# A change to a kernel

A Trainium2 kernel in raw Bass. Each change is traced through the code before it is run; then its result is given, and at the end why.

## The inputs

From the reference program:

~~~python
D_MODEL = 2048
BATCH = 1
SEQ = 256
DEPTH = 1
DEC_BATCH = 8
DEC_SEQ = 1
PAST_LEN = 2048
PAGE_SIZE = 128
N_META = 16
S5_WIDTH = D_MODEL // 2
S5_GROUP_CH = 16
S5_GROUPS = S5_WIDTH // S5_GROUP_CH
S5_STATE = 64
HG_WIDTH = D_MODEL - S5_WIDTH
HG_HEAD_DIM = 128
HG_HEADS = HG_WIDTH // HG_HEAD_DIM
HG_CHUNK = 64
IN_WIDTH = S5_WIDTH + 4 * HG_WIDTH
N_EXPERT_GROUPS = 4
EXPERTS_PER_GROUP = 8
N_EXPERTS = N_EXPERT_GROUPS * EXPERTS_PER_GROUP
EXPERT_TOP_K = 2
EXPERT_HIDDEN = D_MODEL // 4
EPS = 1e-6
kernel_name = "hymba_s5_hgrn2_hmoe_step"
~~~

The reference program's inputs, by name, type and shape:

~~~text
x_prompt: float32 [1, 256, 2048]
x_sample: float32 [8, 1, 2048]
state_s5_re: float32 [1, 8, 64, 64]
state_s5_im: float32 [1, 8, 64, 64]
state_hgrn: float32 [1, 8, 8, 128, 128]
meta_tokens: float32 [16, 2048]
norm_mix: float32 [1, 2048]
w_in: float32 [1, 2048, 5120]
s5_A_re: float32 [1, 64, 64]
s5_A_im: float32 [1, 64, 64]
s5_log_step: float32 [1, 64]
s5_B_re: float32 [1, 64, 64, 16]
s5_B_im: float32 [1, 64, 64, 16]
s5_C_re: float32 [1, 64, 16, 64]
s5_C_im: float32 [1, 64, 16, 64]
s5_D: float32 [1, 1024]
s5_w_glu: float32 [1, 1024, 1024]
s5_b_glu: float32 [1, 1024]
s5_out_gain: float32 [1, 1024]
hg_lb_logits: float32 [2, 1024]
hg_out_gain: float32 [1, 1024]
w_out: float32 [1, 2048, 2048]
norm_ffn: float32 [1, 2048]
w_coarse: float32 [1, 2048, 4]
b_coarse: float32 [1, 4]
w_fine: float32 [1, 2048, 32]
b_fine: float32 [1, 32]
w_gate: float32 [1, 32, 2048, 512]
w_up: float32 [1, 32, 2048, 512]
w_down: float32 [1, 32, 512, 2048]
norm_final: float32 [2048]
~~~

## The kernel

This version passes the check below. Parts that the changes do not touch are left out, as marked.

~~~python
import math
from contextlib import ExitStack
import concourse.bass as bass
from concourse import mybir
F32 = mybir.dt.float32
I32 = mybir.dt.int32
U32 = mybir.dt.uint32
U8 = mybir.dt.uint8
ALU = mybir.AluOpType
ACT = mybir.ActivationFunctionType
AX = mybir.AxisListType
P = 128
# ... lines 13 to 22 left out
    def add(self, ins):
        ins.then_inc(self.sem, 1)
        self.n += 1
    def settle(self):
        self.eng.wait_ge(self.sem, self.n)
    def link(self, ins):
        self.add(ins)
        self.settle()
def hymba_step(nc, t):
    SEQ, D = t["x_prompt"].shape[1:]
    NS = t["x_sample"].shape[0]
    NM = t["meta_tokens"].shape[0]
    TP = NM + SEQ
    T = TP + NS
    TT = [P, P, T - 2 * P]
    KD = D // P
    G5, P5, C5 = t["s5_B_re"].shape[1:]
    W5 = G5 * C5
    N5 = W5 // P
    NJ = G5 * P5 // P
    HG = t["hg_out_gain"].shape[1]
    NH = HG // P
    NE, _, FH = t["w_gate"].shape[1:]
# ... lines 46 to 48 left out
    CB = 256
    CAP = 64
    ROUNDS = -(-T // CAP)
    LAST = TP - 2 * P
    assert D == 2 * W5 == 2 * HG and NE % 2 == 0 and T <= 3 * P and NS == NH and TT[2] == LAST + NS
    ctx = ExitStack()
    with ctx:
        def sb(name, shape, dt=F32):
            return ctx.enter_context(nc.sbuf_tensor(name, shape, dt))
# ... lines 58 to 60 left out
        ring = sb("ring", [P, 6, SLOT])
        AR_N = 5 * N5 * T + KD * T + 2 * 33 * NJ + 8536
        arena = sb("arena", [P, AR_N])
        ident = sb("ident", [P, P])
        ones = sb("ones", [P, P])
        upper = sb("upper", [P, P])
        vecs = sb("vecs", [P, 80])
        sc5 = sb("sc5", [P, 6, NJ])
        masks = sb("masks", [P, 8, P], U8)
        eps_col = sb("eps_col", [P, 1])
# ... lines 71 to 77 stand in the diff
                self.base, self.at = base, at
            def __call__(self, *shape):
                n = math.prod(shape)
                v = self.base[:, self.at:self.at + n]
                self.at += n
                if len(shape) > 1:
                    names = "abcd"[:len(shape)]
                    v = v.rearrange(f"p ({' '.join(names)}) -> p {' '.join(names)}",
                                    **{n_: s for n_, s in zip(names, shape)})
                return v
        upair = ring[:, 4:6, :].rearrange("p a n -> p (a n)")
        c = Carver(arena, 0)
        uT, gT = c(N5, T), c(NH, T)
        gT_at, x1_at = N5 * T, c.at
        qT, GT, kT = c(NH, T), c(NH, T), c(NH, T)
        xnT_at = c.at
        xnT = c(KD, T)
        tab_at = c.at
        turn_table = c(2, NJ, 33)
        rest_at = c.at
        c = Carver(arena, rest_at)
# ... lines 99 to 105 stand in the diff
        Craw, CP = [c(N5, P5), c(N5, P5)], [c(N5, 2, P5), c(N5, 2, P5)]
        Btmp = [c(NJ, C5), c(NJ, C5)]
        assert c.at == rest_at + 7168
        Zs, fin = c(2, NS, NJ), c(2, 1 + NS, NJ)
# ... lines 110 to 112 left out
        LW = [TP if b <= 8 else 2 * P for b in LV]
        LO = [sum(LW[:i]) for i in range(len(LV))]
        c = Carver(arena, rest_at)
        QK = [c(sum(LW)), c(sum(LW))]
        att, qG, kG = ([c(TP), c(TP)] for _ in range(3))
        kGt, Sst = ([c(3, P), c(3, P)] for _ in range(2))
        assert c.at <= rest_at + 7168
# ... lines 120 to 126 stand in the diff
        xraw = Carver(arena, x1_at)(3, D)
        c = Carver(upair, 0)
        v_tok = c(3, HG)
        mat_at = c.at
        BT, CT = [c(N5, P), c(N5, P)], [c(N5, P), c(N5, P)]
        v_part = c(4, CB)
        assert c.at <= 2 * SLOT
# ... lines 134 to 139 stand in the diff
        ang_r, ang_n, ang_cos, ang_sin = (c(NJ, 33) for _ in range(4))
        z_tmp = [c(NS, NJ), c(NS, NJ)]
        assert c.at <= 2 * SLOT
        c = Carver(arena, tab_at)
        iI, iJ, iX, iota_i = (c(P).bitcast(I32) for _ in range(4))
        mX, mG, mL = c(P), c(P), c(P)
        c = Carver(arena, x1_at)
        x1, wr = c(3, D), c(KD, NG + NE)
        assert c.at <= xnT_at
        xn2T = Carver(arena, xnT_at)(KD, T)
# ... lines 150 to 153 left out
        _, xg0, xg1 = c(D), c(D), c(D)
# ... lines 155 to 177 left out
        gmax, fmax = sb("gmax", [P, 3, 8]), sb("fmax", [P, 3, 8])
        gidx, fidx = sb("gidx", [P, 3, 8], U32), sb("fidx", [P, 3, 8], U32)
        extra_i = sb("extra_i", [P, 1], I32)
        idx_tok = [sb(f"idx_tok{i}", [CAP, 1], U32) for i in range(2)]
        idx_dst = [sb(f"idx_dst{i}", [CAP, 1], U32) for i in range(2)]
# ... lines 183 to 188 stand in the diff
            return [sem(n) for n in names.split()]
        x_loaded, vec_loaded, s5_loaded, wr_loaded = sems("x_loaded vec_loaded s5_loaded wr_loaded")
        slot_loaded = [sem(f"slot_loaded{i}") for i in range(6)]
        pool_consts, dve_consts, act_step, dve_step, pool_step = sems("pool_consts dve_consts act_step dve_step pool_step")
        x_rms, xn_made, xt_done, xt_copied, vec_t, vec_copied = sems("x_rms xn_made xt_done xt_copied vec_t vec_copied")
        lb_in, lb_exp = sems("lb_in lb_exp")
        s5_exp_in, s5_exp, s5_sin_in, s5_sin, s5r_ready = sems("s5_exp_in s5_exp s5_sin_in s5_sin s5r_ready")
        par_t, par_copied, ang_ready, table_ready = sems("par_t par_copied ang_ready table_ready")
        mat_ready, mat_t, mat_copied = sems("mat_ready mat_t mat_copied")
        proj_done, proj_read, v_summed, g_done, g_read, silu_done = sems(
            "proj_done proj_read v_summed g_done g_read silu_done")
        bu_done, bu_read, turn_ready, turn_used = sems("bu_done bu_read turn_ready turn_used")
        h_ready, h_used, y_done, y5_ready, fin_copied = sems("h_ready h_used y_done y5_ready fin_copied")
        gelu_done, k_ready, lnf_done, G_ready = sems("gelu_done k_ready lnf_done G_ready")
        diff_ready, exp_ready, qk_ready, att_done, att_read = sems("diff_ready exp_ready qk_ready att_done att_read")
        kgt_done, kgt_copied, st_done, st_ready, o_done, o_copied = sems("kgt_done kgt_copied st_done st_ready o_done o_copied")
# ... lines 205 to 211 stand in the diff
        x_again, out_done, x1_ready = sems("x_again out_done x1_ready")
        r_rms, r_rstd, xn2_ready, xn2_stored, xt2_done, xt2_copied = sems(
            "r_rms r_rstd xn2_ready xn2_stored xt2_done xt2_copied")
        logit_done, sm_in, sm_exp, route_ready, rank_done, lists_ready = sems(
            "logit_done sm_in sm_exp route_ready rank_done lists_ready")
        oh_ready, list_done, idx_ready, tr_done, xgT_ready, wait_carried = sems(
            "oh_ready list_done idx_ready tr_done xgT_ready wait_carried")
        gathered, scattered = ([sem(f"{n}{i}") for i in range(2)] for n in ("gathered", "scattered"))
        gate_up_done, act_ready, h_made, hT_done, hT_ready, down_done, rows_ready, rows_free = sems(
            "gate_up_done act_ready h_made hT_done hT_ready down_done rows_ready rows_free")
        moe_done, gfin_loaded, ysum_done, f_rms, out_ready, out_stored = sems(
            "moe_done gfin_loaded ysum_done f_rms out_ready out_stored")
        yrow_loaded = [sem(f"yrow_loaded{i}") for i in range(2)]
        PART_AT = {"u": 0, "q": W5, "f": W5 + HG, "v": W5 + 2 * HG, "g": W5 + 3 * HG}
        NB = W5 // CB
        STEPS = [(part, m) for part in "ufqv" for m in range(NB)]
        NW, NO = len(STEPS), D // CB
        PRE_SLOTS = 4
        HEAD_BLOCKS = [("g", 0, 2), ("glu", 0, 4), ("g", 1, 4), ("g", 2, 6), ("glu", 1, 8), ("g", 3, 8)]
        G_BLOCK = [NW + i for i, blk in enumerate(HEAD_BLOCKS) if blk[0] == "g"]
        GLU_BLOCK = [NW + i for i, blk in enumerate(HEAD_BLOCKS) if blk[0] == "glu"]
        OUT_AT = NW + len(HEAD_BLOCKS)
# ... lines 234 to 246 stand in the diff
        G_TILE = NJ - NH
        assert STEP_OF[G_TILE] > LN_STEP
        def token_rows(tile):
# ... lines 250 to 254 left out
            return [(0, prompt[2 * P - NM:SEQ]), (LAST, sample)]
# ... lines 256 to 268 left out
        def _(sp):
            def load_gate_up(e, q):
                w = t["w_gate"] if q % 2 == 0 else t["w_up"]
                half = D // 2
# ... lines 273 to 275 left out
            def load_down(e, s):
                half = FH // 2
# ... lines 278 to 280 left out
            def pre_load(n):
                last = n - PRE_SLOTS
                if last >= OUT_AT:
                    sp.wait_ge(out_done, 2 * (last - OUT_AT + 1))
                elif last >= NW:
                    kind, _, used = HEAD_BLOCKS[last - NW]
                    sp.wait_ge(g_done if kind == "g" else glu_done, used)
                elif last >= 0:
                    sp.wait_ge(proj_done, 2 * (last + 1))
# ... lines 290 to 301 left out
            for tile in range(3):
                for at, rows in token_rows(tile):
                    sp.dma_start(xraw[at:at + rows.shape[0], tile, :], rows).then_inc(x_loaded, 16)
            for n in range(NW + PRE_SLOTS):
                pre_load(n)
            def load_S0(b):
                if b >= 3:
                    sp.wait_ge(os_done, b - 2)
                    sp.wait_ge(S0_stored[b % 3], 16 * (b // 3))
                else:
# ... lines 312 to 321 stand in the diff
                if b + 3 < NS:
                    load_S0(b + 3)
                for n in {0: (20,), 2: (22,), 3: (21,), 4: (23,)}.get(b, ()):
                    pre_load(n)
            sp.wait_ge(yT_ready, 2)
            for tile in range(3):
                for at, rows in token_rows(tile):
                    sp.dma_start(x1[at:at + rows.shape[0], tile, :], rows).then_inc(x_again, 16)
            sp.dma_start(wr[:, :, 0:NG], t["w_coarse"][0].rearrange("(k p) n -> p k n", p=P)).then_inc(wr_loaded, 16)
            sp.dma_start(wr[:, :, NG:NG + NE], t["w_fine"][0].rearrange("(k p) n -> p k n", p=P)).then_inc(wr_loaded, 16)
            for n in range(OUT_AT + 2, NPRE):
                pre_load(n)
            for b in range(2):
                sp.wait_ge(S0_stored[b], 16 * len(range(b, NS, 3)))
            for s in (4, 5):
                load_down(0, s)
            for q in range(4):
                sp.wait_ge(out_done, 2 * (NO - 3 + q))
                load_gate_up(0, q)
            def round_loads(R):
                with sp.Fori(1 if is_first(R) else 0, NE) as e:
                    x = e + R * NE
                    for q in range(4):
                        sp.wait_ge(gate_up_done, x * 2 + (q // 2 - 1))
                        load_gate_up(e, q)
                    for s in (4, 5):
                        sp.wait_ge(down_done, x * 2 + (s - 5))
                        load_down(e, s)
            run_rounds(sp, round_loads)
            sp.wait_ge(moe_done, 1)
            sp.dma_start(gfin, t["norm_final"].rearrange("(a n) -> a n", a=1).broadcast_to([P, D])).then_inc(gfin_loaded, 16)
            for tile in range(3):
                if tile == 2:
                    sp.wait_ge(ysum_done, 1)
# ... lines 356 to 360 left out
            for tile in range(3):
                sp.wait_ge(out_ready, tile + 1)
                if tile == 0:
                    sp.dma_start(y[0:P - NM, :], x1[NM:P, 0, :]).then_inc(out_stored, 16)
                elif tile == 1:
                    sp.dma_start(y[P - NM:2 * P - NM, :], x1[:, 1, :]).then_inc(out_stored, 16)
                else:
                    sp.dma_start(y[2 * P - NM:SEQ, :], x1[0:LAST, 2, :]).then_inc(out_stored, 16)
                    sp.dma_start(t["y_sample"][:, 0, :], x1[LAST:LAST + NS, 2, :]).then_inc(out_stored, 16)
            sp.wait_ge(out_stored, 64)
            for b in range(3):
                sp.wait_ge(S0_stored[b], 16 * len(range(b, NS, 3)))
            for b in range(2):
                sp.wait_ge(st_stored[b], 16 * NH // 2)
        @block.scalar
        def _(act):
            for name, at in (("norm_mix", V_MIX), ("norm_ffn", V_FFN), ("s5_D", V_D), ("s5_b_glu", V_BGLU),
                             ("s5_out_gain", V_G5), ("hg_lb_logits", V_LB0), ("hg_out_gain", V_GH)):
                rows = t[name].rearrange("a (k p) -> (a k) p", p=P)
                act.dma_start(vrow[at:at + rows.shape[0], :], rows).then_inc(vec_loaded, 16)
# ... lines 381 to 383 left out
            for z, name in enumerate(("state_s5_re", "state_s5_im")):
                src = t[name][0].rearrange("(h b) (j g) p -> h b j (g p)", g=2, h=2)
                for half in range(2):
                    act.dma_start(h0row[:, z, half, :], src[half].rearrange("b j n -> (b j) n")).then_inc(s5_loaded, 16)
# ... lines 388 to 390 left out
            act.dma_start(bias36[:, 0:NG], t["b_coarse"].broadcast_to([P, NG])).then_inc(wr_loaded, 16)
            act.dma_start(bias36[:, NG:NG + NE], t["b_fine"].broadcast_to([P, NE])).then_inc(wr_loaded, 16)
            step = Chain(act, act_step)
            def token_rms(src, scratch, signal):
# ... lines 395 to 398 left out
                for tile in range(3):
                    n = TT[tile]
                    s = token_stats[0:n, tile:tile + 1]
                    nc.scalar.activation(s, s, ACT.Sqrt, bias=eps_col[0:n, :], scale=1.0 / D).then_inc(signal, 1)
# ... lines 403 to 409 left out
            act.wait_ge(lb_in, 1)
            nc.scalar.activation(lb_tmp[:, 0:2, :], lb_tmp[:, 0:2, :], ACT.Exp).then_inc(lb_exp, 1)
# ... lines 412 to 420 stand in the diff
                act.wait_ge(proj_done, unit + 1)
                bank, i = PB[unit % 4], 2 * m + b
                if part == "u":
                    ins = nc.scalar.activation(uT[:, i, :], bank[:, 0:T], ACT.Copy)
                elif part == "f":
                    ins = nc.scalar.activation(GT[:, i, :], bank[:, 0:T], ACT.Sigmoid)
                elif part == "q":
                    ins = nc.scalar.activation(qT[:, i, :], bank[:, 0:T], ACT.Copy, scale=float(P) ** -0.5)
                elif b == 0:
                    ins = nc.scalar.activation(v_tok[:, 0:2, m * CB:(m + 1) * CB],
                                               bank[:, 0:2 * CB].rearrange("p (a n) -> p a n", a=2), ACT.Copy)
                else:
                    if m:
                        act.wait_ge(v_summed, m)
                    for a in range(4):
                        ins = nc.scalar.activation(v_part[0:TT[2], a, :], bank[32 * a:32 * a + TT[2], 0:CB], ACT.Copy)
# ... lines 437 to 453 stand in the diff
            keep_last(NJ - 1)
            act.wait_ge(y5_ready, N5)
            nc.scalar.activation(uT, uT, ACT.Gelu_apprx_tanh).then_inc(gelu_done, 1)
            def keep_g(i):
                act.wait_ge(g_done, i + 1)
                nc.scalar.activation(gT[:, i, :], PB[2][:, 0:T], ACT.Copy).then_inc(g_read, 1)
            def exponents(h):
# ... lines 461 to 467 left out
                nc.scalar.activation(qG[b], GT[:, h, 0:TP], ACT.Exp)
                nc.scalar.activation(chunk_decay[b][:, :], GT[:, h, 2 * P - 1:TP:LAST], ACT.Exp)
                for c0, n in CHUNKS:
                    ins = nc.scalar.activation(kG[b][:, c0:c0 + n], GT[:, h, c0:c0 + n], ACT.Exp,
                                               bias=GT[:, h, c0 + n - 1:c0 + n], scale=-1.0)
                ins.then_inc(exp_ready, 1)
            keep_g(0)
            act.wait_ge(fin_copied, NJ)
# ... lines 476 to 487 stand in the diff
                act.wait_ge(o_done, h + 1)
                nc.scalar.activation(kT[:, h, 0:TP], PB[6][:, 0:TP], ACT.Copy).then_inc(o_copied, 1)
            act.wait_ge(g_read, NH)
            nc.scalar.activation(gT, gT, ACT.Silu).then_inc(silu_done, 1)
            act.wait_ge(y5g_ready, 1)
            nc.scalar.activation(sgT, uT, ACT.Square).then_inc(sq_ready, 1)
            act.wait_ge(samp_copied, 1)
            act.wait_ge(o_copied, NH)
            nc.scalar.activation(qT, kT, ACT.Square).then_inc(sq_ready, 1)
            act.wait_ge(ss_done, 1)
            nc.scalar.activation(rms5, PB[3][:, 0:T], ACT.Sqrt, bias=eps_col[:, :], scale=1.0 / W5).then_inc(rt_ready, 1)
            for h in range(NH):
                act.wait_ge(ss_done, h + 2)
                nc.scalar.activation(GT[:, h, :], PB[4 + h % 2][:, 0:T], ACT.Sqrt, bias=eps_col[:, :],
                                     scale=1.0 / P).then_inc(rt_ready, 1)
            for z in range(2):
                act.wait_ge(fin_t, z + 1)
                nc.scalar.activation(fin_rows[0:3 * NJ, z, :, :], PB[z][0:3 * NJ, 0:3 * P].rearrange("p (a n) -> p a n", a=3),
                                     ACT.Copy).then_inc(fin_read, 1)
            act.wait_ge(fin_read, 2)
            for z, (pn, sn) in enumerate((("s5_re_prompt", "s5_re_sample"), ("s5_im_prompt", "s5_im_sample"))):
                act.dma_start(t[pn][0, 0].rearrange("(j g) p -> j (g p)", g=2), fin_rows[0:NJ, z, 0, :]).then_inc(fin_stored, 16)
                rows = t[sn][0].rearrange("b (j g) p -> (b j) (g p)", g=2)
                act.dma_start(rows[0:2 * NJ], fin_rows[NJ:3 * NJ, z, 0, :]).then_inc(fin_stored, 16)
                act.dma_start(rows[2 * NJ:5 * NJ], fin_rows[0:3 * NJ, z, 1, :]).then_inc(fin_stored, 16)
                act.dma_start(rows[5 * NJ:8 * NJ], fin_rows[0:3 * NJ, z, 2, :]).then_inc(fin_stored, 16)
            act.wait_ge(fin_stored, 16 * 8)
            act.wait_ge(x1_ready, 2 * NO)
            act.wait_ge(S0_stored[2], 16 * len(range(2, NS, 3)))
            token_rms(x1, yout[0], r_rms)
            act.wait_ge(r_rstd, 1)
            for tile in range(3):
                n = TT[tile]
                nc.scalar.activation(xn_rows[0:n, tile, :], x1[0:n, tile, :], ACT.Copy,
                                     scale=token_stats[0:n, 3 + tile:4 + tile]).then_inc(xn2_ready, 1)
# ... lines 523 to 528 left out
            nc.scalar.activation(chunk_decay[0][:, :], chunk_decay[0][:, :], ACT.Copy).then_inc(rows_ready, 1)
            def round_act(R):
                with act.Fori(0, NE // 2) as i:
                    for b in range(2):
# ... lines 533 to 536 left out
                        nc.scalar.activation(up[0:CAP, :], PB[b][CAP:P, :], ACT.Copy).then_inc(act_ready, 1)
# ... lines 538 to 544 left out
            for tile in range(3):
# ... lines 546 to 549 left out
                nc.scalar.activation(s, s, ACT.Sqrt, bias=eps_col[0:n, :], scale=1.0 / D).then_inc(f_rms, 1)
        @block.gpsimd
        def _(pool):
# ... lines 553 to 567 left out
            pool.wait_ge(table_ready, 2)
            pool.wait_ge(mat_t, 8)
            for j in range(NJ):
                b = j % 2
                if j >= 2:
                    pool.wait_ge(turn_used, j - 1)
# ... lines 574 to 587 left out
            pool.wait_ge(y5_ready, N5)
            for h in range(NH):
# ... lines 590 to 601 left out
                pool.tensor_tensor(S0[h % 3], S0[h % 3], fs[:, :, h:h + 1].broadcast_to([P, NH, P]), ALU.mult) \
                    .then_inc(S0_decayed, 1)
# ... lines 604 to 635 left out
        def _(pe):
            pe.wait_ge(pool_consts, 4)
            pe.wait_ge(vec_loaded, 16 * 7)
            pe.transpose(PB[7][:, 0:80], vrow[0:80, :], ident[0:80, 0:80]).then_inc(vec_t, 1)
            def transpose_tokens(src, ready, done, copied):
                for tile in range(3):
                    n = TT[tile]
                    pe.wait_ge(ready, tile + 1)
                    for q in range(KD // 4):
# ... lines 645 to 647 left out
                        for a in range(4):
                            k = 4 * q + a
                            ins = pe.transpose(PB[unit % 4][:, a * P:a * P + n], src[0:n, tile, k * P:(k + 1) * P],
                                               ident[0:n, 0:n])
                        ins.then_inc(done, 1)
            transpose_tokens(xraw, xn_made, xt_done, xt_copied)
            def last_tile(bank, lhs, w):
                for k in range(KD):
                    at = 32 * (k % 4)
# ... lines 657 to 663 stand in the diff
                pe.wait_ge(slot_loaded[s], 16 * (n // PRE_SLOTS + 1))
                if n == 0:
                    pe.wait_ge(xt_copied, 12)
                for b in range(2):
                    unit = 2 * n + b
                    if unit >= 4:
                        pe.wait_ge(proj_read, unit - 3)
                    bank = PB[unit % 4]
# ... lines 672 to 692 stand in the diff
                if j % 4 == 0:
                    pe.wait_ge(proj_read, i + 1)
                if j >= 1:
                    pe.wait_ge(bu_read, j)
                else:
                    pe.wait_ge(mat_copied, 8)
                for z in range(2):
                    ins = pe.matmul(PB[4 + z][:, 0:T], BT[z][rows, i, :], uT[rows, i, :], start=True, stop=True)
                ins.then_inc(bu_done, 1)
            def y_of(j):
                i, a = j // 4, j % 4
                pe.wait_ge(h_ready, j + 1)
# ... lines 705 to 711 stand in the diff
                if n == 0:
                    pe.wait_ge(s5r_ready, 1)
                    pe.wait_ge(vec_copied, 1)
                    for q, row in enumerate((3, 5, 8, 9, 6, 7)):
                        ins = pe.transpose(PB[7][:, P + q * NJ:P + (q + 1) * NJ], r5[0:NJ, row, :], ident[0:NJ, 0:NJ])
                    ins.then_inc(par_t, 1)
                    for z in range(2):
                        for half in range(2):
                            at = z * 2 * P + half * P
                            ins = pe.transpose(PB[6][:, at:at + P], h0row[:, z, half, :], ident[:, :])
                    ins.then_inc(par_t, 1)
                else:
                    pe.wait_ge(mat_ready, n)
                    pe.wait_ge(par_copied, 2)
                    for z in range(2):
                        for q in range(2):
                            bank = PB[4 + 2 * z + q]
                            if n == 2:
                                pe.wait_ge(mat_copied, 2 * z + q + 1)
                            for a in range(4):
                                i = 4 * q + a
                                src = BP[z][:, i, :] if n == 1 else CP[z][:, i].rearrange("p a b -> p (a b)")
                                ins = pe.transpose(bank[:, a * P:(a + 1) * P], src, ident[:, :])
# ... lines 735 to 749 stand in the diff
                if ks[0] == 0:
                    pe.wait_ge(slot_loaded[s], 16 * (n // PRE_SLOTS + 1))
                    if i >= 1:
                        pe.wait_ge(glu_read, i)
                for k in ks:
                    ins = pe.matmul(PB[2][:, 0:T], slot(s, KD)[:, k, (i % 2) * P:(i % 2 + 1) * P], xnT[:, k, :],
                                    start=(k == 0), stop=(k == KD - 1))
                if ks[-1] == KD - 1:
# ... lines 758 to 774 stand in the diff
                s = n % PRE_SLOTS
                pe.wait_ge(slot_loaded[s], 16 * (n // PRE_SLOTS + 1))
                for k in range(N5):
                    ins = pe.matmul(PB[2][:, 0:T], slot(s, N5)[:, k, (h % 4) * P:(h % 4 + 1) * P], uT[:, k, :],
                                    start=(k == 0), stop=(k == N5 - 1))
                ins.then_inc(glu_done, 1)
# ... lines 781 to 803 left out
                for q, (c0, n_) in enumerate(CHUNKS):
                    ins = pe.matmul(PB[3][:, q * P:(q + 1) * P], kGt[b][0:n_, q, :], v_tok[0:n_, q, cols], start=True, stop=True)
# ... lines 806 to 808 left out
                if h >= 1:
                    pe.wait_ge(o_copied, h)
                for q, (c0, n_) in enumerate(CHUNKS):
                    if q:
                        pe.matmul(PB[6][:, c0:c0 + n_], Sst[b][:, q - 1, :], qG[b][:, c0:c0 + n_], start=True, stop=False)
                    ins = pe.matmul(PB[6][:, c0:c0 + n_], v_tok[0:n_, q, cols], att[b][0:n_, c0:c0 + n_],
# ... lines 815 to 824 stand in the diff
                    ins = pe.transpose(PB[z][0:3 * NJ, a * P:(a + 1) * P], flat[:, a * 3 * NJ:(a + 1) * 3 * NJ], ident[:, :])
                ins.then_inc(fin_t, 1)
            pe.wait_ge(sq_ready, 1)
            for i in range(N5):
                ins = pe.matmul(PB[3][:, 0:T], ones[:, :], sgT[:, i, :], start=(i == 0), stop=(i == N5 - 1))
            ins.then_inc(ss_done, 1)
            pe.wait_ge(sq_ready, 2)
            for h in range(NH):
                if h >= 2:
                    pe.wait_ge(rt_ready, h)
                pe.matmul(PB[4 + h % 2][:, 0:T], ones[:, :], qT[:, h, :], start=True, stop=True).then_inc(ss_done, 1)
# ... lines 836 to 880 left out
            def turn_64(out, rows, waits):
                eye = ident[0:CAP, 0:CAP]
                return pe.matmul(out, rows, eye, start=True, stop=True) if waits else pe.transpose(out, rows, eye)
# ... lines 884 to 887 left out
            def round_pe(R):
# ... lines 889 to 896 left out
                with pe.Fori(0, NE // 2) as i:
                    for b in range(2):
# ... lines 899 to 924 left out
                        for half in range(2):
                            pe.wait_ge(slot_loaded[4 + half], x * 16 + 16)
# ... lines 927 to 936 left out
        def _(dve):
# ... lines 938 to 951 left out
            nc.vector.tensor_copy(vecs[:, :], PB[7][:, 0:80]).then_inc(vec_copied, 1)
# ... lines 953 to 966 left out
            TTo(lb_tmp[:, 1, :], vecs[:, V_LB1:V_LB1 + 8], lb_tmp[:, 2, :], ALU.subtract).then_inc(lb_in, 1)
# ... lines 968 to 1046 left out
            TS(ang_sin, ang_sin, 0.5, -0.5, ALU.min, ALU.max).then_inc(ang_ready, 1)
# ... lines 1048 to 1050 left out
            TS(ang_cos, ang_cos, 0.5, -0.5, ALU.min, ALU.max).then_inc(ang_ready, 1)
            fr, fi = (sc5[:, q, :].unsqueeze(2).broadcast_to([P, NJ, C5]) for q in (4, 5))
            for z in range(2):
# ... lines 1054 to 1057 left out
                for g in range(2):
                    rows = slice(64 * g, 64 * g + 64)
# ... lines 1060 to 1066 left out
            dve.wait_ge(table_ready, 2)
# ... lines 1068 to 1073 left out
            def make_k(h):
                dve.wait_ge(proj_read, 4 * NB)
                step.link(TS(GT[:, h, :], GT[:, h, :], one_minus_lb[:, h:h + 1], lb[:, h:h + 1], ALU.mult, ALU.add))
                step.add(nc.vector.tensor_copy(fs[:, h, :], GT[:, h, TP:T]))
                TS(kT[:, h, :], GT[:, h, :], -1.0, 1.0, ALU.mult, ALU.add).then_inc(k_ready, 1)
            def sum_ln_f(h):
                dve.wait_ge(lnf_done, 1)
                for c0, n in CHUNKS:
                    ins = nc.vector.tensor_tensor_scan(GT[:, h, c0:c0 + n], ones[:, 0:1].broadcast_to([P, n]),
                                                       GT[:, h, c0:c0 + n], 0.0, ALU.mult, ALU.add)
                ins.then_inc(G_ready, 1)
            def add_v_parts(n):
                m = STEPS[n][1]
                dve.wait_ge(proj_read, 2 * n + 2)
                v = v_part[0:TT[2]]
                step.link(TTo(v[:, 0:2, :], v[:, 0:2, :], v[:, 2:4, :], ALU.add))
# ... lines 1090 to 1110 stand in the diff
                for z in range(2):
                    step.add(nc.vector.tensor_tensor_scan(Gs[:, z], sc5[:, 0, j:j + 1].broadcast_to([P, TP]), Wt[:, z], 0.0,
                                                          ALU.mult, ALU.add))
                step.settle()
                step.add(TTo(M1[:, 0], Gs[:, 0], cos, ALU.mult))
                step.add(TTo(M1[:, 1], Gs[:, 1], cos, ALU.mult))
# ... lines 1117 to 1127 stand in the diff
                    make_k(j - F_TILE)
                if j >= G_TILE:
                    sum_ln_f(j - G_TILE)
                n = STEP_OF[j] - 1
                if STEPS[n][0] == "v" and STEP_OF[j - 1] == n:
# ... lines 1133 to 1139 stand in the diff
            step.settle()
            for h in range(NH):
                b = h % 2
                dve.wait_ge(exp_ready, h + 1)
                for l, B in enumerate(LV):
                    o = QK[b][:, LO[l]:LO[l] + LW[l]].rearrange("p (n two b) -> p n two b", two=2, b=B)
                    for side, src in ((0, kT), (1, qT)):
                        s = src[:, h, 0:LW[l]].rearrange("p (n two b) -> p n two b", two=2, b=B)
# ... lines 1148 to 1159 stand in the diff
                for l in range(8):
                    u = 8 * h + l
                    dve.wait_ge(att_done, u + 1)
# ... lines 1163 to 1165 left out
                    ins = nc.vector.copy_predicated(att[b][:, 0:2 * P].rearrange("p (a n) -> p a n", a=2),
                                                    masks[:, l, :].unsqueeze(1).broadcast_to([P, 2, P]),
# ... lines 1168 to 1175 left out
                for q in range(3):
                    part = PB[3][:, q * P:(q + 1) * P]
                    if q == 0:
                        ins = nc.vector.tensor_copy(Sst[b][:, 0, :], part)
                    else:
# ... lines 1181 to 1190 stand in the diff
            for i in range(N5):
                ins = STT(uT[:, i, :], uT[:, i, :], vecs[:, V_G5 + i:V_G5 + i + 1], rms5, ALU.mult, ALU.mult)
            ins.then_inc(yT_ready, 1)
            dve.wait_ge(rt_ready, 1 + NH)
            step.link(nc.vector.reciprocal(GT, GT))
            for h in range(NH):
                step.add(STT(kT[:, h, :], kT[:, h, :], vecs[:, V_GH + h:V_GH + h + 1], GT[:, h, :], ALU.mult, ALU.mult))
            step.settle()
            dve.wait_ge(silu_done, 1)
            TTo(gT, gT, kT, ALU.mult).then_inc(yT_ready, 1)
# ... lines 1201 to 1216 left out
            nc.vector.reciprocal(token_stats[0:TT[2], 5:6], token_stats[0:TT[2], 2:3]).then_inc(r_rstd, 1)
# ... lines 1218 to 1233 left out
            TTo(e8, lg[:, :, 0:NG], gmax[:, :, 0:1].broadcast_to([P, 3, NG]), ALU.subtract).then_inc(sm_in, 1)
# ... lines 1235 to 1251 left out
            TTo(dv, fmax[:, :, 1], fmax[:, :, 0], ALU.subtract).then_inc(sm_in, 1)
# ... lines 1253 to 1292 left out
            def places(e):
                TTo(oh[:, :, :], rankm[:, :, bass.ds(e, 1)].broadcast_to([P, 3, CAP]),
                    slotid.unsqueeze(1).broadcast_to([P, 3, CAP]), ALU.is_equal).then_inc(oh_ready, 1)
# ... lines 1296 to 1370 left out
~~~

## The check

Each version is built for the chip and then run in the instruction-level simulator with its race detector on. The run must end, and the outputs must be finite and agree with the reference within bounds. A version can fail by a data race, a semaphore race, a deadlock, NaN or inf, wrong values, a read of memory that it has not written, or a refusal by the build. The simulator fills memory that was never written with NaN and refuses most reads of bytes that still belong to an earlier tile. The race detector takes semaphore waits and drains, with what follows from them, as order. Queue order serves between TensorE's matmuls and transposes, except in the row-tile case below; on another engine it does not order a compute instruction's write after an earlier compute instruction's read, whatever the distance. It also counts as data races, when nothing orders them, two engines on one PSUM bank and 32-partition quadrant, reads included; two matmuls from different row tiles of one tiling mode into one bank and quadrant; and two Pool instructions in which different Q7 cores both read or both write the same 16 partitions, the cores being counted from each operand's start partition. A wait on an engine's compute instruction covers its earlier compute instructions. Most reads of SBUF or PSUM bytes last written under another tensor's name are refused, padding included.

## Change 1, to the kernel above

~~~diff
--- before.py
+++ after.py
@@ -71,7 +71,7 @@
         token_stats = sb("token_stats", [P, 8])
         lb, one_minus_lb, lb_tmp = sb("lb", [P, NH]), sb("one_minus_lb", [P, NH]), sb("lb_tmp", [P, 3, NH])
         parity = sb("parity", [P, 3])
-        fs, ks, qs = (sb(n, [P, NH, NS]) for n in ("f_samples", "k_samples", "q_samples"))
+        fs, ks = (sb(n, [P, NH, NS]) for n in ("f_samples", "k_samples"))
         chunk_decay = [sb(f"chunk_decay{i}", [P, 2]) for i in range(2)]
         class Carver:
             def __init__(self, base, at):
@@ -99,7 +99,8 @@
         turn = [c(2, TP), c(2, TP)]
         turn_tmp = [c(2, TP), c(2, TP)]
         M1, M2, Wt, Gs = c(2, TP), c(2, TP), c(2, TP), c(2, TP)
-        Hst = [c(2, T), c(2, T)]
+        NHST = 3
+        Hst = [c(2, T) for _ in range(NHST)]
         assert c.at <= rest_at + 7168
         c = Carver(arena, rest_at)
         Braw, BP = [c(NJ, C5), c(NJ, C5)], [c(N5, P), c(N5, P)]
@@ -120,7 +121,8 @@
         c = Carver(arena, tab_at)
         S0_last, vk = c(NH, P), c(NH, P)
         assert c.at <= rest_at
-        fin_rows = Carver(arena, xnT_at)(2, 3, P)
+        c = Carver(arena, xnT_at)
+        fin_rows, o_rows = c(2, 3, P), c(2, P)
         c = Carver(arena, gT_at)
         vrow, h0row, r5 = c(P), c(2, 2, P), c(12, P)
         assert c.at <= x1_at
@@ -134,6 +136,7 @@
         c = Carver(upair, mat_at)
         sgT = c(N5, T)
         S0 = [c(NH, P), c(NH, P), S0_last]
+        q_own = c(NH, NS, NS)
         assert c.at <= 2 * SLOT
         c = Carver(upair, 0)
         xsq = c(D)
@@ -183,6 +186,7 @@
         gcol = [sb(f"gcol{i}", [CAP, 1]) for i in range(2)]
         PB = [ctx.enter_context(nc.psum_tensor(f"bank{i}", [P, 512], F32)) for i in range(8)]
         xn_dram = nc.dram_tensor("xn_rows", [T, D], F32, kind="Internal").ap()
+        v_dram = nc.dram_tensor("v_samples", [NS, HG], F32, kind="Internal").ap()
         y_dram = nc.dram_tensor("expert_rows", [2 * T, D], F32, kind="Internal").ap()
         V_MIX, V_FFN, V_D, V_BGLU, V_G5, V_LB0, V_LB1, V_GH = 0, KD, 32, 40, 48, 56, 64, 72
         def sems(names):
@@ -205,7 +209,8 @@
         S0_loaded = [sem(f"S0_loaded{i}") for i in range(3)]
         S0_stored = [sem(f"S0_stored{i}") for i in range(3)]
         st_stored = [sem(f"st_stored{i}") for i in range(2)]
-        S0_decayed, vb_done, S1_ready, os_done, samp_copied = sems("S0_decayed vb_done S1_ready os_done samp_copied")
+        S0_decayed, v_stored, v_spread, S1_ready, os_done = sems("S0_decayed v_stored v_spread S1_ready os_done")
+        os_copied, os_turned, samp_copied = sems("os_copied os_turned samp_copied")
         glu_done, glu_read, y5g_ready, sq_ready, ss_done, rt_ready, yT_ready = sems(
             "glu_done glu_read y5g_ready sq_ready ss_done rt_ready yT_ready")
         fin_t, fin_read, fin_stored = sems("fin_t fin_read fin_stored")
@@ -234,13 +239,17 @@
         NPRE = OUT_AT + NO
         FILLS = [len(range(s, NPRE, PRE_SLOTS)) for s in range(4)] + [0, 0]
         MOE_SLOT = (2, 3, 0, 1)
-        QUARTERS = 4
+        EIGHTHS = 8
         S5_TILES = {}
         for j in range(NJ):
-            at = QUARTERS * NB + j * QUARTERS * (NW - NB) // NJ
-            S5_TILES[divmod(at, QUARTERS)] = j
+            at = EIGHTHS * NB + j * EIGHTHS * (NW - NB) // NJ
+            S5_TILES[divmod(at, EIGHTHS)] = j
         STEP_OF = {j: n for (n, _), j in S5_TILES.items()}
         assert len(S5_TILES) == NJ
+        PARAMETERS_AT = [(NB - 2, 0), (NB - 1, 0), (NB - 1, 4)]
+        def half_tiles(n, b):
+            per_half = EIGHTHS if STEPS[n][0] == "v" else EIGHTHS // 2
+            return [S5_TILES[n, q] for q in range(b * per_half, min((b + 1) * per_half, EIGHTHS)) if (n, q) in S5_TILES]
         CHUNKS = ((0, P), (P, P), (2 * P, LAST))
         F_TILE = min(j for j in range(NJ) if STEPS[STEP_OF[j]][0] == "q") + 1
         LN_STEP = STEP_OF[F_TILE + NH - 1] + 1
@@ -312,10 +321,21 @@
                     sp.wait_ge(y5_ready, N5)
                     sp.wait_ge(v_summed, NB)
                 sp.dma_start(S0[b % 3], t["state_hgrn"][0, b].rearrange("h k v -> k h v")).then_inc(S0_loaded[b % 3], 16)
-            for b in range(3):
-                load_S0(b)
+            def spread_v(b):
+                if b:
+                    sp.wait_ge(S1_ready, b)
+                sp.dma_start(vk, v_dram[b:b + 1, :].broadcast_to([P, HG])).then_inc(v_spread, 16)
+            sp.wait_ge(v_summed, NB)
+            sp.dma_start(v_dram, v_tok[LAST:TT[2], 2, :]).then_inc(v_stored, 16)
+            load_S0(0)
+            sp.wait_ge(v_stored, 16)
+            spread_v(0)
+            load_S0(1)
+            load_S0(2)
             for b in range(NS):
                 sp.wait_ge(S1_ready, b + 1)
+                if b + 1 < NS:
+                    spread_v(b + 1)
                 sp.dma_start(t["hgrn_sample"][0, b].rearrange("h k v -> k h v"), S0[b % 3]).then_inc(S0_stored[b % 3], 16)
                 sp.wait_ge(st_ready, 3 * (b + 1))
                 sp.dma_start(t["hgrn_prompt"][0, 0, b], Sst[b % 2][:, 2, :]).then_inc(st_stored[b % 2], 16)
@@ -412,9 +432,6 @@
             act.wait_ge(s5_sin_in, 1)
             nc.scalar.activation(r5[0:NJ, 6, :], r5[0:NJ, 4, :], ACT.Sin).then_inc(s5_sin, 1)
             nc.scalar.activation(r5[0:NJ, 7, :], r5[0:NJ, 5, :], ACT.Sin).then_inc(s5_sin, 1)
-            for z, ang in ((1, ang_sin), (0, ang_cos)):
-                act.wait_ge(ang_ready, 2 - z)
-                nc.scalar.activation(turn_table[:, z], ang, ACT.Sin, scale=6.283185).then_inc(table_ready, 1)
             def evac(n, b):
                 part, m = STEPS[n]
                 unit = 2 * n + b
@@ -437,17 +454,21 @@
                 ins.then_inc(proj_read, 1)
             def keep_last(j):
                 act.wait_ge(h_ready, j + 1)
-                nc.scalar.activation(fin[:, :, :, j], Hst[j % 2][:, :, TP - 1:T], ACT.Copy).then_inc(fin_copied, 1)
+                nc.scalar.activation(fin[:, :, :, j], Hst[j % NHST][:, :, TP - 1:T], ACT.Copy).then_inc(fin_copied, 1)
             for n in range(NW):
+                if n == PARAMETERS_AT[0][0]:
+                    for z, ang in ((1, ang_sin), (0, ang_cos)):
+                        act.wait_ge(ang_ready, 2 - z)
+                        nc.scalar.activation(turn_table[:, z], ang, ACT.Sin, scale=6.283185).then_inc(table_ready, 1)
                 if STEPS[n] == ("f", 0):
                     act.wait_ge(xt_done, 12)
                 if STEPS[n] == ("v", 0):
                     act.wait_ge(mat_copied, 8)
                 for b in range(2):
                     evac(n, b)
-                    for q in (2 * b, 2 * b + 1):
-                        if S5_TILES.get((n, q), 0) >= 1:
-                            keep_last(S5_TILES[n, q] - 1)
+                    for j in half_tiles(n, b):
+                        if j >= 1:
+                            keep_last(j - 1)
                 if n == LN_STEP:
                     act.wait_ge(k_ready, NH)
                     nc.scalar.activation(GT, GT, ACT.Ln).then_inc(lnf_done, 1)
@@ -476,12 +497,12 @@
             exponents(0)
             for h in range(NH):
                 b = h % 2
+                act.wait_ge(glu_done, h + 1)
+                nc.scalar.activation(sgT[:, h, :], PB[2][:, 0:T], ACT.Sigmoid,
+                                     bias=vecs[:, V_BGLU + h:V_BGLU + h + 1]).then_inc(glu_read, 1)
                 act.wait_ge(kgt_done, h + 1)
                 nc.scalar.activation(kGt[b][:, 0:2, :], PB[7][:, 0:2 * P].rearrange("p (a n) -> p a n", a=2), ACT.Copy)
                 nc.scalar.activation(kGt[b][0:LAST, 2, :], PB[7][0:LAST, 2 * P:3 * P], ACT.Copy).then_inc(kgt_copied, 1)
-                act.wait_ge(glu_done, h + 1)
-                nc.scalar.activation(sgT[:, h, :], PB[2][:, 0:T], ACT.Sigmoid,
-                                     bias=vecs[:, V_BGLU + h:V_BGLU + h + 1]).then_inc(glu_read, 1)
                 if h + 1 < NH:
                     exponents(h + 1)
                     keep_g(h + 1)
@@ -657,7 +678,7 @@
                     ins = pe.matmul(bank[at:at + TT[2], 0:CB], lhs[k][:, 2 * P:T], w[:, k, :], start=(k < 4), stop=(k >= KD - 4),
                                     tile_position=(0, at))
                 return ins
-            def project(n, quarter_work):
+            def project(n, eighth_work):
                 part, _ = STEPS[n]
                 s = n % PRE_SLOTS
                 w = slot(s, KD)
@@ -672,21 +693,19 @@
                     if part == "v" and b == 0:
                         for tile in range(2):
                             for k in range(KD):
+                                if k % 4 == 0:
+                                    eighth_work(tile * 4 + k // 4)
                                 ins = pe.matmul(bank[:, tile * CB:(tile + 1) * CB], xnT[:, k, tile * P:(tile + 1) * P],
                                                 w[:, k, :], start=(k == 0), stop=(k == KD - 1))
-                            if tile == 0:
-                                quarter_work(0)
                     elif part == "v":
-                        quarter_work(2)
                         ins = last_tile(bank, [xnT[:, k] for k in range(KD)], w)
                     else:
                         for k in range(KD):
+                            if k % 4 == 0:
+                                eighth_work(b * 4 + k // 4)
                             ins = pe.matmul(bank[:, 0:T], w[:, k, b * P:(b + 1) * P], xnT[:, k, :],
                                             start=(k == 0), stop=(k == KD - 1))
-                            if k == KD // 2 - 1:
-                                quarter_work(2 * b)
                     ins.then_inc(proj_done, 1)
-                    quarter_work(2 * b + 1)
             def bu(j):
                 i, a = j // 4, j % 4
                 rows = slice(32 * a, 32 * a + 32)
@@ -705,7 +724,7 @@
                 if a == 0 and i >= 1:
                     pe.wait_ge(y5_ready, i)
                 for z in range(2):
-                    ins = pe.matmul(PB[6][32 * a:32 * a + 32, 0:T], CT[z][:, i, 32 * a:32 * a + 32], Hst[j % 2][:, z, :],
+                    ins = pe.matmul(PB[6][32 * a:32 * a + 32, 0:T], CT[z][:, i, 32 * a:32 * a + 32], Hst[j % NHST][:, z, :],
                                     start=(z == 0), stop=(z == 1))
                 ins.then_inc(h_used, 1)
             def parameters(n):
@@ -735,15 +754,15 @@
                             ins.then_inc(mat_t, 1)
             for n in range(NW):
                 def between(q):
+                    if (n, q) in PARAMETERS_AT:
+                        parameters(PARAMETERS_AT.index((n, q)))
                     if (n, q) in S5_TILES:
                         j = S5_TILES[n, q]
                         bu(j)
-                        if j >= 1:
-                            y_of(j - 1)
-                    elif q == QUARTERS - 1 and 1 <= n <= 3:
-                        parameters(n - 1)
+                        if j >= 2:
+                            y_of(j - 2)
                 project(n, between)
-            y_of(NJ - 1)
+            y_of(NJ - 2)
             def project_g(i, ks):
                 n = G_BLOCK[i // 2]
                 s = n % PRE_SLOTS
@@ -758,17 +777,12 @@
                     ins.then_inc(g_done, 1)
             pe.wait_ge(proj_read, 2 * NW)
             project_g(0, range(KD))
+            y_of(NJ - 1)
             pe.wait_ge(y5_ready, N5)
             pe.wait_ge(v_summed, NB)
             for h in range(NH):
                 b = h % 2
                 cols = slice(h * P, (h + 1) * P)
-                if h >= 1:
-                    pe.wait_ge(S1_ready, h)
-                for z in range(2):
-                    ins = pe.matmul(PB[z][:, :], ident[0:TT[2], LAST + h:LAST + h + 1].broadcast_to([TT[2], P]),
-                                    v_tok[0:TT[2], 2, z * 512:(z + 1) * 512], start=True, stop=True)
-                ins.then_inc(vb_done, 1)
                 pe.wait_ge(gelu_done, 1)
                 pe.wait_ge(g_read, h + 1)
                 n = GLU_BLOCK[h // 4]
@@ -815,10 +829,17 @@
                                     start=(q == 0), stop=True)
                 ins.then_inc(o_done, 1)
                 pe.wait_ge(S1_ready, h + 1)
-                for hd in range(NH):
-                    at = 3 * P + hd * NS + h
-                    ins = pe.matmul(PB[7][:, at:at + 1], S0[h % 3][:, hd, :], qs[:, hd, h:h + 1], start=True, stop=True)
+                for half in range(2):
+                    for a in range(4):
+                        ins = pe.matmul(PB[half][32 * a:32 * a + NS, 0:P], q_own[:, 4 * half + a, h, :],
+                                        S0[h % 3][:, 4 * half + a, :], start=(h == 0), stop=(h == NS - 1),
+                                        tile_position=(0, 32 * a))
                 ins.then_inc(os_done, 1)
+            pe.wait_ge(os_copied, 1)
+            for hd in range(NH):
+                rows = slice(32 * (hd % 4), 32 * (hd % 4) + NS)
+                ins = pe.transpose(PB[7][:, hd * NS:(hd + 1) * NS], o_rows[rows, hd // 4, :], ident[rows, rows])
+            ins.then_inc(os_turned, 1)
             for z in range(2):
                 flat = fin[:, z].rearrange("p a b -> p (a b)")
                 for a in range(3):
@@ -1090,21 +1111,22 @@
                 TTo(v_tok[0:TT[2], 2, m * CB:(m + 1) * CB], v[:, 0, :], v[:, 1, :], ALU.add).then_inc(v_summed, 1)
             for j in range(NJ):
                 b = j % 2
+                hst = Hst[j % NHST]
                 re, im = PB[4], PB[5]
                 cos, sin = turn[b][:, 0], turn[b][:, 1]
                 dve.wait_ge(bu_done, j + 1)
                 dve.wait_ge(turn_ready, j + 1)
-                if j >= 2:
-                    dve.wait_ge(h_used, j - 1)
-                    dve.wait_ge(fin_copied, j - 1)
+                if j >= NHST:
+                    dve.wait_ge(h_used, j - NHST + 1)
+                    dve.wait_ge(fin_copied, j - NHST + 1)
                 if j >= 1:
                     dve.wait_ge(h_ready, j)
                 step.add(TTo(M1[:, 0], re[:, 0:TP], cos, ALU.mult))
                 step.add(TTo(M1[:, 1], im[:, 0:TP], cos, ALU.mult))
                 step.add(TTo(M2[:, 0], im[:, 0:TP], sin, ALU.mult))
                 step.add(TTo(M2[:, 1], re[:, 0:TP], sin, ALU.mult))
-                step.add(TTo(Hst[b][:, 0, TP:T], re[:, TP:T], Zs[:, 0, :, j], ALU.add))
-                TTo(Hst[b][:, 1, TP:T], im[:, TP:T], Zs[:, 1, :, j], ALU.add).then_inc(bu_read, 1)
+                step.add(TTo(hst[:, 0, TP:T], re[:, TP:T], Zs[:, 0, :, j], ALU.add))
+                TTo(hst[:, 1, TP:T], im[:, TP:T], Zs[:, 1, :, j], ALU.add).then_inc(bu_read, 1)
                 step.settle()
                 step.add(TTo(Wt[:, 0], M1[:, 0], M2[:, 0], ALU.add))
                 step.link(TTo(Wt[:, 1], M1[:, 1], M2[:, 1], ALU.subtract))
@@ -1117,11 +1139,10 @@
                 step.add(TTo(M2[:, 0], Gs[:, 1], sin, ALU.mult))
                 step.add(TTo(M2[:, 1], Gs[:, 0], sin, ALU.mult))
                 step.settle()
-                TTo(Hst[b][:, 0, 0:TP], M1[:, 0], M2[:, 0], ALU.subtract).then_inc(turn_used, 1)
-                TTo(Hst[b][:, 1, 0:TP], M1[:, 1], M2[:, 1], ALU.add).then_inc(h_ready, 1)
-                if j % 4 == 3:
-                    i = j // 4
-                    dve.wait_ge(h_used, j + 1)
+                TTo(hst[:, 0, 0:TP], M1[:, 0], M2[:, 0], ALU.subtract).then_inc(turn_used, 1)
+                TTo(hst[:, 1, 0:TP], M1[:, 1], M2[:, 1], ALU.add).then_inc(h_ready, 1)
+                for i in ((j - 5) // 4,) if j % 4 == 1 and j > 1 else (N5 - 1,) if j == NJ - 1 else ():
+                    dve.wait_ge(h_used, 4 * i + 4)
                     STT(uT[:, i, :], uT[:, i, :], vecs[:, V_D + i:V_D + i + 1], PB[6][:, 0:T], ALU.mult, ALU.add) \
                         .then_inc(y5_ready, 1)
                 if F_TILE <= j < F_TILE + NH:
@@ -1133,7 +1154,11 @@
                     add_v_parts(n)
             add_v_parts(NW - 1)
             step.add(nc.vector.tensor_copy(ks[:, :, :], kT[:, :, TP:T]))
-            step.add(nc.vector.tensor_copy(qs[:, :, :], qT[:, :, TP:T]))
+            dve.wait_ge(y5_ready, N5)
+            dve.wait_ge(v_summed, NB)
+            step.link(nc.vector.memset(q_own, 0.0))
+            for b in range(NS):
+                step.add(nc.vector.tensor_copy(q_own[:, :, b, b:b + 1], qT[:, :, TP + b:TP + b + 1]))
             dve.wait_ge(fin_copied, NJ)
             for b in range(2):
                 step.add(nc.vector.memset(att[b], 0.0))
@@ -1148,12 +1173,8 @@
                         TTo(o[:, :, side, :], o[:, :, side, :], s[:, :, side, :], ALU.mult)
                 TTo(qG[b], qG[b], qT[:, h, 0:TP], ALU.mult)
                 TTo(kG[b], kG[b], kT[:, h, 0:TP], ALU.mult).then_inc(qk_ready, 1)
-                dve.wait_ge(vb_done, h + 1)
-                if h >= 1:
-                    dve.wait_ge(S1_ready, h)
-                for z in range(2):
-                    step.add(TTo(vk[:, 4 * z:4 * z + 4, :], PB[z][:, :].rearrange("p (a n) -> p a n", a=4),
-                                 ks[:, 4 * z:4 * z + 4, h:h + 1].broadcast_to([P, 4, P]), ALU.mult))
+                dve.wait_ge(v_spread, 16 * (h + 1))
+                step.add(TTo(vk, vk, ks[:, :, h:h + 1].broadcast_to([P, NH, P]), ALU.mult))
                 step.settle()
                 dve.wait_ge(S0_decayed, h + 1)
                 TTo(S0[h % 3], S0[h % 3], vk, ALU.add).then_inc(S1_ready, 1)
@@ -1181,10 +1202,19 @@
                         dve.wait_ge(st_ready, 3 * h + q)
                         ins = STT(Sst[b][:, q, :], Sst[b][:, q - 1, :], chunk_decay[b][:, q - 1:q], part, ALU.mult, ALU.add)
                     ins.then_inc(st_ready, 1)
+            dve.wait_ge(os_done, NS)
+            for half in range(2):
+                for a in range(4):
+                    rows = slice(32 * a, 32 * a + NS)
+                    ins = nc.vector.tensor_copy(o_rows[rows, half, :], PB[half][rows, 0:P])
+                    if 4 * half + a == NH - 1:
+                        ins.then_inc(os_copied, 1)
+                    else:
+                        step.add(ins)
             dve.wait_ge(glu_read, NH)
             TTo(uT, uT, sgT, ALU.mult).then_inc(y5g_ready, 1)
-            dve.wait_ge(os_done, NS)
-            nc.vector.tensor_copy(kT[:, :, TP:T], PB[7][:, 3 * P:3 * P + NH * NS].rearrange("p (h b) -> p h b", h=NH)) \
+            dve.wait_ge(os_turned, 1)
+            nc.vector.tensor_copy(kT[:, :, TP:T], PB[7][:, 0:NH * NS].rearrange("p (h b) -> p h b", h=NH)) \
                 .then_inc(samp_copied, 1)
             dve.wait_ge(rt_ready, 1)
             step.link(nc.vector.reciprocal(rms5, rms5))
~~~

### Trace

1. The hunks, in order.
 - `qs` is dropped. `Hst` goes from 2 to `NHST = 3` buffers.
 - `o_rows` [2,P] is carved behind `fin_rows` at `xnT_at`. `q_own` [NH,NS,NS] is carved in `upair` after `S0`.
 - DRAM `v_dram` is added. Semaphore `vb_done` goes; `v_stored v_spread os_copied os_turned` arrive.
 - `QUARTERS` becomes `EIGHTHS`; `PARAMETERS_AT` and `half_tiles` are new.
 - SP: `spread_v` fills `vk` by a broadcast DMA from `v_dram`.
 - ACT: the turn-table sines move to `n == 2`; `keep_last` uses `NHST`; the sigmoid moves before the `kGt` copies.
 - PE: `eighth_work`; `y_of` lags by two; `vb` matmuls on PB[0], PB[1] are removed; sample outputs accumulate in PB[0], PB[1] with column tiles; eight transposes of `o_rows` into PB[7] are added.
 - DVE: `hst` rotation, delayed y5, `q_own` fill, `vk` multiplied in place, PB[0]/PB[1] copied to `o_rows`, final copy from PB[7].

2. Sizes. TP = 272, T = 280, LAST = 16, TT[2] = 24, NJ = 32, NB = 4, NW = 16. The S5 scratch is 1088 + 1088 + 4·544 + 3·560 = 6032 of 7168 elements. With `slot(s, KD)` at 16·256 = 4096, `upair` is 3072 + 2240 + 2048 + 512 = 7872 of 8192. `o_rows` ends 1024 elements into `xnT`, which has 4480. All fit.

3. Schedule. `at = 32 + 3j`, so tile 0 sits at (4,0), tile 10 at (7,6), tile 31 at (15,5). In v steps `eighth_work(tile * 4 + k // 4)` visits 0..7 in b = 0, and `half_tiles` gives all to b = 0 and `range(8, 8)` to b = 1. Elsewhere b·4 + k//4 matches `per_half = 4`. The parameters run at (2,0), (3,0), (3,4), all visited in u steps.

4. Does ACT waiting `ang_ready` at n = 2 block PE? `parameters(0)` at (2,0) needs unit 4, that is `proj_read` 1, which comes from step 0. `parameters(1)` at (3,0) needs `proj_read` 3, from step 1. Neither needs ACT past n = 2. The omitted DVE lines before `ang_ready` were formerly met before any evacuation, since the ACT table block stood ahead of the loop, so they need none of their own; through `parameters(0)`, now at (2,0), they need only `proj_read` 1.

5. S5 pipeline. DVE tile j waits `h_used` j−2, met by `y_of(j-3)`, issued after `bu(j-1)`; and `fin_copied` j−2, met by `keep_last(j-3)` in the half of tile j−2. In a v half with tiles j, j+1, j+2, `bu(j+2)` needs DVE tile j+1, which needs `keep_last(j-2)`, done in the half of tile j−1, an earlier one. No cycle there.

6. y5 delay. `y_of(4i)` waits `y5_ready` i, produced on DVE at tile 4i+1 after `h_used` 4i, from `y_of(4i-1)`, issued after `bu(4i+1)`. `y_of(4i)` comes after `bu(4i+2)`, which needs only `bu_read` of tile 4i+1. At the end, tile 29 does i = 6 and tile 31 does i = 7 with `h_used` 32. `y_of(31)` follows `project_g(0)`, which needs `proj_read` 32; the last evacuation needs `v_summed` 3, made at DVE tile 30 (first of step 15). This closes too.

7. `v_dram` and `vk`. The store follows `v_summed` NB, and the broadcast read follows `v_stored` 16. The Trainium skill (DMA) says the full increment shows the data landed, so the DRAM read is ordered. The first write to `vk` follows `load_S0(0)`, which waits `y5_ready` N5, so the turn table is finished. `spread_v(b)` waits `S1_ready` b, whose instruction is the reader of `vk`; DVE waits `v_spread` 16·(h+1) with one transfer in flight. The in-place multiply is followed by `step.settle()`.

8. `q_own` overlaps old `v_part` bytes. DVE waits `y5_ready` N5 and `v_summed` NB, links the memset, then writes the diagonal column b of sample b. PE reads after `S1_ready` h+1, a later DVE instruction, so it is covered. Every read element was zeroed or written.

9. Sample matmuls: lhsT is [128, 8], rhs is [128, 128], output `PB[half][32a:32a+8, 0:P]` at `(0, 32 * a)`. All four use the full 128 rows and differ in column tile, each in its own quadrant. `start=(h == 0)` clears only that bank and quadrant, so groups do not disturb one another. Column h of `q_own` alone is nonzero, so row h gains sample h only. Whether the left-out attention lines use PB[0] or PB[1] cannot be read; the old loop rewrote both every h.

10. Evacuation: DVE waits `os_done` NS, copies four quadrants per bank, and the last copy raises `os_copied`, covering the earlier ones. `o_rows` lies over `xnT`; its last projections precede the final `os_done` in PE order. PE waits `os_copied` before reading, and the later `fin_t` writes of PB[0], PB[1] come after the same wait.

11. The new transposes: `rows = slice(32 * (hd % 4), 32 * (hd % 4) + NS)`, `pe.transpose(PB[7][:, hd * NS:(hd + 1) * NS], o_rows[rows, hd // 4, :], ident[rows, rows])`.
 - hd = 0: operands at partitions 0..7, output PB[7][0:128, 0:8].
 - hd = 1: partitions 32..39, output columns 8:16.
 - hd = 3: partitions 96..103, columns 24:32.
 - hd = 4: partitions 0..7 again, columns 32:40.

12. Which part of the array does each use? The Trainium skill (TensorE) takes the row tile from where the operands start in SBUF. Eight contraction rows at 0, 32, 64, 96 are row tiles 0, 32, 64, 96 of one mode: 32 rows by 128 output columns. Every output spans all 128 partitions, so all four quadrants of bank 7 are written by each.

13. Is there order between hd = 0 and hd = 1? The loop holds no wait; only the last transpose carries `os_turned`. Queue order does not serve across row tiles. The Trainium skill (PSUM) says different row tiles may not access one bank at the same time and that software must synchronise them; different columns of the bank do not help. The check names this same pair as a race.

14. Does a neighbour already do this safely? `bu(j)` changes row tile with j, but waits `bu_read` j, a DVE increment after the earlier matmul, between two writes of PB[4+z]. The new loop has no such link. The 16-row chunk matmuls start at partition 0, in a different mode from the 128-row ones, so they are no parallel.

15. Rest: the final copy to `kT` waits `os_turned`, and the sigmoid's earlier place matches PE, which issues glu within the head before the state matmuls. No second fault found.

16. Forecast: slots, schedule and DMA order hold. The certain fault is the run of eight transposes from four row tiles into all quadrants of PB[7] with nothing between, met once per run on every schedule. It should be reported as a data race on that bank.

Verdict before the run: it fails with a data race (chance of passing: 8 in 100).

### Result

The version failed with a data race.

~~~text
PsumBankConflict: PSUM bank conflict (core 0): PE WRITE(bank7) and the earlier PE WRITE(bank7) both use PSUM bank 7, partitions 0-31, and nothing orders them: the earlier instruction is PE instruction #1308 and engine PE is only synchronized with PE instructions through #1307. PSUM collision: two Tensor Engine matmuls from different row tiles (stationary operands at SBUF partitions 0 and 32, tiling mode 32x128) write the same PSUM bank quadrant (partitions 0-127 and 0-127) without ordering. The PE array runs different row tiles of one tiling mode concurrently; on trn2 this is NRT error 1004 (PSUM_COLLISION) at 4 or more fp32 columns per matmul and silently wrong sums at 1-2 columns.
Prior Instruction I-3092 :  PE Matmult wait:S[os_copied]>=1 out=[dt.float32@bank7_set:[[512, 128], [1, 8]]] in=[dt.float32@ident_set:[[128, 8], [1, 8]], dt.float32@arena_set+11968:[[26328, 8], [1, 128]]] start_tensor_calc=True stop_tensor_calc=True is_transpose=True tile_size=(32, 128) tile_position=(0, 0) 
Current Instruction I-3093 :  PE Matmult out=[dt.float32@bank7_set+8:[[512, 128], [1, 8]]] in=[dt.float32@ident_set+4128:[[128, 8], [1, 8]], dt.float32@arena_set+854464:[[26328, 8], [1, 128]]] start_tensor_calc=True stop_tensor_calc=True is_transpose=True tile_size=(32, 128) tile_position=(32, 0) 
~~~

## Trying a fix

Steps 11 to 13 already found this fault. #1308 (I-3092) is the transpose for hd = 0, stationary operand at partition 0; I-3093 is hd = 1, at partition 32, writing bank7+8. PE was synchronised only through #1307. Each transpose must wait for the preceding one to complete, the wrap from 96 to 0 included.

~~~diff
--- before.py
+++ after.py
@@ -839,6 +839,8 @@
             for hd in range(NH):
                 rows = slice(32 * (hd % 4), 32 * (hd % 4) + NS)
-                ins = pe.transpose(PB[7][:, hd * NS:(hd + 1) * NS], o_rows[rows, hd // 4, :], ident[rows, rows])
-            ins.then_inc(os_turned, 1)
+                if hd >= 1:
+                    pe.wait_ge(os_turned, hd)
+                pe.transpose(PB[7][:, hd * NS:(hd + 1) * NS], o_rows[rows, hd // 4, :], ident[rows, rows]) \
+                    .then_inc(os_turned, 1)
             for z in range(2):
                 flat = fin[:, z].rearrange("p a b -> p (a b)")
@@ -1214,5 +1216,5 @@
             dve.wait_ge(glu_read, NH)
             TTo(uT, uT, sgT, ALU.mult).then_inc(y5g_ready, 1)
-            dve.wait_ge(os_turned, 1)
+            dve.wait_ge(os_turned, NH)
             nc.vector.tensor_copy(kT[:, :, TP:T], PB[7][:, 0:NH * NS].rearrange("p (h b) -> p h b", h=NH)) \
                 .then_inc(samp_copied, 1)
~~~

Each transpose raises os_turned on completion, and the next waits for that count, so all seven pairs in bank 7 are ordered. DVE waits for NH = 8, so it copies all heads. The counts rise from 1 to 8 with only PE as producer, and no wait asks for an increment issued later, so no deadlock arises. No space is added. The remaining risk is a later fault in the left-out lines or in the sample values, which the early stop may have hidden. Chance of passing: 88 in 100.

The patched version passed the check.

The run bears out the cause, and the patch cures the fault: bank 7 stays shared, and every adjacent pair, each of two different row tiles, is now ordered. It gives up the overlap of those row tiles. "Each transpose must wait" holds for one shared bank in this order of `hd`; issued in the order 0, 4, 1, 5, 2, 6, 3, 7, the transposes would need a wait only at the three changes of row tile. A bank per row tile, with its reuse guarded and the final copy changed to match, is another place to mend. The patched version was not run on a chip.

## Why change 1 failed

The deciding rule, in the stated check, is that TensorE queue order does not serve across row tiles of one tiling mode that write one bank and quadrant. Before the change the sample matmuls into bank 7 contracted over all 128 partitions, so they had no differing row tiles and queue order was enough.

A chip would be harmed: eight fp32 columns exceed the four from which the message gives NRT error 1004.

The trace in hindsight. The forecast was right; steps 11 to 13 decided it. Step 14 could add that the 16-row chunk matmuls, which start at partition 0, use row tile 0 only. Recounted, the numbers of steps 2, 3 and 5 hold: 6032, 7872, tile 31 at (15,5). Step 9 leaves the use of PB[0] and PB[1] by left-out attention lines open; the patched version keeps those accumulations and passes, which settles that doubt for the simulator. Step 2 rests on `slot(s, KD)` for the slot size.

To carry over. When transposes or matmuls with few contraction rows take operands at partitions 0, 32, 64 and 96, work out each one's row tile. Where different row tiles of one tiling mode write one PSUM bank and quadrant, give each row tile its own bank, or put a wait on completion wherever the row tile changes; disjoint columns of one bank are not enough.
